# A change to a kernel

A Trainium2 kernel in Tile for eight cores. Each change is traced through the code before it is run; then its result is given, and at the end why.

## The inputs

From the reference program:

~~~python
D_MODEL = 1024
BATCH = 1
SEQ = 1024
DEPTH = 2
CHUNK = 64
HEAD_DIM = 64
N_HEADS = D_MODEL // HEAD_DIM
A_BLOCK = 128
A_GROUP_CH = 128
A_WIDTH = D_MODEL
A_GROUPS = A_WIDTH // A_GROUP_CH
B_HEADS = N_HEADS
IDX_HEADS = 8
IDX_DIM = 64
TOPK_MAX = 256
Q_BLOCK = 128
C_HEADS = N_HEADS
C_KV_HEADS = N_HEADS // 8
WINDOW = 128
WINDOW_CHUNKS = WINDOW // CHUNK
N_BUCKETS = 32
MAX_DISTANCE = 128
D_FF = 4 * D_MODEL
EPS = 1e-6
N_EVEN = (DEPTH + 1) // 2
N_ODD = DEPTH // 2
EVEN_IN_WIDTHS = (A_WIDTH, A_WIDTH, B_HEADS * HEAD_DIM, HEAD_DIM, HEAD_DIM,
                  IDX_HEADS * IDX_DIM, IDX_DIM, IDX_HEADS)
EVEN_OUT_WIDTH = A_WIDTH + B_HEADS * HEAD_DIM
ODD_IN_WIDTH = C_HEADS * HEAD_DIM + 2 * C_KV_HEADS * HEAD_DIM
kernel_name = "hybrid_streaming_gmlp_dsa_swa_block"
_drawn_inputs = setup_float32
def setup_float32(seed: int = 0) -> dict:
    key = jax.random.key(0)
    ks = jax.random.split(key, 16)
    f32 = jnp.float32
    nrm = lambda k, shape, scale: jax.random.normal(k, shape, f32) * scale
    return {
        "x": nrm(ks[0], (BATCH, SEQ, D_MODEL), 1.0),
        "rel_bias": nrm(ks[1], (N_BUCKETS, N_HEADS), 0.5),
        "norm_g": 1.0 + nrm(ks[2], (DEPTH, 4, D_MODEL), 0.05),
        "ffn_w1": nrm(ks[3], (DEPTH, D_MODEL, D_FF), D_MODEL ** -0.5),
        "ffn_w2": nrm(ks[4], (DEPTH, D_FF, D_MODEL), D_FF ** -0.5),
        "ab_w_in": nrm(ks[5], (N_EVEN, D_MODEL, sum(EVEN_IN_WIDTHS)), D_MODEL ** -0.5),
        "ab_w_out": nrm(ks[6], (N_EVEN, EVEN_OUT_WIDTH, D_MODEL), EVEN_OUT_WIDTH ** -0.5),
        "a_w_s": nrm(ks[7], (N_EVEN, A_GROUPS, A_BLOCK, A_BLOCK), A_BLOCK ** -0.5),
        "a_b_s": 1.0 + nrm(ks[8], (N_EVEN, A_GROUPS, A_BLOCK), 0.01),
        "a_ln_g": 1.0 + nrm(ks[9], (N_EVEN, A_WIDTH), 0.05),
        "a_ln_b": nrm(ks[10], (N_EVEN, A_WIDTH), 0.02),
        "c_w_in": nrm(ks[11], (N_ODD, D_MODEL, ODD_IN_WIDTH), D_MODEL ** -0.5),
        "c_w_out": nrm(ks[12], (N_ODD, C_HEADS * HEAD_DIM, D_MODEL), (C_HEADS * HEAD_DIM) ** -0.5),
        "c_sinks": nrm(ks[13], (N_ODD, C_HEADS), 1.0),
    }
def setup_float32(seed=0):
    import zlib
    import numpy as np
    out = dict(_drawn_inputs(seed))
    spreads = {}
    factors = {}
    for name, (base, spread) in spreads.items():
        noise = np.random.default_rng([zlib.crc32(name.encode()), seed]).standard_normal(out[name].shape)
        drawn = base * np.exp(spread * noise) if base else spread * noise
        out[name] = __import__('jax').numpy.asarray(drawn.astype(out[name].dtype))
    for name, factor in factors.items():
        out[name] = (out[name] * factor).astype(out[name].dtype)
    return out
def setup_inputs():
    return {k: jnp.asarray(v).astype(jnp.bfloat16) for k, v in setup_float32(0).items()}
~~~

## The kernel

This version passes the check below. Parts that the changes do not touch are left out, as marked.

~~~python
import math
from contextlib import ExitStack
import ml_dtypes
import numpy as np
import concourse.bass as bass
from concourse import mybir
from concourse.libnrt import PhysicalAddress
from concourse.replica_groups import get_dma_mask_from_physical, logical_to_physical_core_id
BF = mybir.dt.bfloat16
F32 = mybir.dt.float32
ACT = mybir.ActivationFunctionType
ALU = mybir.AluOpType
AX = mybir.AxisListType
NEG = -30000.0
NEG2 = -65536.0
BIG = -1.0e30
EPS = 1e-6
NIT = 8
DEPTH_DMA = 3
GATE = 4
RG = [list(range(8))]
def input_shard_spec():
    return {"x": (None, ("core_a", "core_b", "hbm"), None)}
def _bucket_onehot():
    rel = np.arange(-255, 128)
    n = np.abs(rel)
    nf = np.maximum(n, 1).astype(np.float32)
    large = 8 + (np.log(nf / np.float32(8)) / np.float32(math.log(16.0)) * np.float32(8)).astype(np.int32)
    large = np.minimum(large, 15)
    b = np.where(rel > 0, 16, 0) + np.where(n < 8, n, large)
    oh = np.zeros((32, 384), np.float32)
    oh[b, np.arange(383)] = 1.0
    oh[15, :383] -= 1.0
    return oh.astype(ml_dtypes.bfloat16)
def kernel(tc, ins, outs):
    nc = tc.nc
    out = outs[0]
    bf = lambda a: np.ascontiguousarray(a).astype(ml_dtypes.bfloat16)
    SYNC = mybir.DependencyInfo(mybir.DependencyClass.Sync, mybir.DependencyReason.DATA)
    c_id = nc.inline_tensor(bf(np.concatenate([np.eye(128), np.eye(128)[::-1]], axis=1)), name="c_id")
# ... lines 41 to 54 left out
    vec_d = nc.dram_tensor("vec_d", [16, 384], BF)
    x = ins["x"]
    kpn = lambda w: w.rearrange("(k p) n -> p k n", p=128)
    w3 = kpn(ins["ab_w_in"][0])
    wo3 = kpn(ins["ab_w_out"][0])
# ... lines 60 to 62 left out
    ET = mybir.EngineType
# ... lines 64 to 66 left out
    with es, tc.manual_schedule(engines={ET.PE, ET.Activation, ET.DVE, ET.Pool, ET.SP}):
        pool = lambda name, bufs=1, st=es, **k: st.enter_context(tc.sbuf_pool(name=name, bufs=bufs, **k))
        cp = pool("const")
        ap = pool("act")
        wr = pool("wring", 6)
        psB = es.enter_context(tc.psum_pool(name="psB", bufs=2))
        psC = es.enter_context(tc.psum_pool(name="psC", bufs=2))
        pss = ExitStack()
        es.enter_context(pss)
        psA = pss.enter_context(tc.psum_pool(name="psA", bufs=2))
        ep = pool("early", 1, early)
        rings = [wr] * 6
        state = {"n": 0}
        wdmas = []
        def big():
            return psA.tile([128, 1024], F32, name="big")
        def bank(dt=F32):
            return psB.tile([128, 512 if dt == F32 else 1024], dt, name="bank" + ("f" if dt == F32 else "b"), tag="bank")
        def psmall(dt):
            return psC.tile([128, 1024], dt, name="smallb", tag="small")
        def small():
            return psC.tile([128, 512], F32, name="small", tag="small")
        def wdma(o, i):
            d = nc.sync.dma_start(out=o, in_=i)
            if len(wdmas) >= DEPTH_DMA:
                tc.add_manual_dep(d.ins, wdmas[-DEPTH_DMA].ins.name, SYNC, reason="weight load pacing")
            if state.get("after"):
                state["after"][1] -= 1
                tc.add_manual_dep(d.ins, state["after"][0].ins.name, SYNC, reason="exchange first")
                if not state["after"][1]:
                    state["after"] = None
            wdmas.append(d)
        def load_w(src):
            t = rings[state["n"] % len(rings)].tile([128, 8, 1024], BF, name="w")
            state["n"] += 1
            for k in range(0, 8, 2):
                wdma(t[:, k:k + 2, :], src[:, k:k + 2, :])
            return t
        xt = ap.tile([128, 1024], BF, name="xt")
        nc.sync.dma_start(out=xt[:], in_=x[0])
        mhalf = cp.tile([128, 1], F32, name="mhalf")
        nc.vector.memset(mhalf[:], -0.5)
        junkV = cp.tile([128, 1024], BF, name="junkV")
        heat = cp.tile([128, 256], BF, name="heat")
        nc.vector.memset(heat[:], 0.5)
        warm = cp.tile([128, 1], F32, name="warm")
        nc.scalar.activation(warm[:], mhalf[:], ACT.Gelu)
        ngr = ep.tile([64, 128], BF, name="ngr")
        nc.scalar.dma_start(out=ngr[:], in_=ng.rearrange("l i (k p) -> (l i k) p", p=128))
        rows = cp.tile([4, 1024], BF, name="rows")
        idf = cp.tile([128, 256], BF, name="idf")
        nc.sync.dma_start(out=idf[:], in_=c_id[:, :])
        ident, flip = idf[:, 0:128], idf[:, 128:256]
        widx = ep.tile([128, 8, 712], BF, name="widx", tag="widx")
# ... lines 121 to 124 left out
        onesf = cp.tile([128, 128], F32, name="onesf")
        nc.vector.memset(onesf[:], 1.0)
        mine = ep.tile([128, 322], BF, name="mine")
        nc.vector.memset(mine[:, 320:322], 1.0)
        adm = ep.tile([128, 1024], BF, name="adm")
        nc.vector.memset(adm[:, 896:1024], 0.0)
        nc.vector.memset(adm[0:64, 960:1024], BIG)
        NPW = 4 * NIT + 2
        NPX = NPW + 3
        bnd = ep.tile([128, 3], F32, name="bnd")
        nc.gpsimd.memset(bnd[:, 0:2], 768.0)
        nc.gpsimd.memset(bnd[:, 2:3], 512.0)
        pwt = ep.tile([128, NPX], F32, name="pwt")
        nc.gpsimd.dma_start(out=pwt[:], in_=c_pw[0:1, :].to_broadcast([128, NPX]))
        oh = ep.tile([32, 384], BF, name="oh")
        nc.gpsimd.dma_start(out=oh[:], in_=c_oh[:, :])
        rb = ep.tile([32, 16], BF, name="rb")
        nc.gpsimd.dma_start(out=rb[:], in_=ins["rel_bias"][:, :])
        selt = cp.tile([8, 8, 128], BF, name="selt")
        nc.gpsimd.dma_start(out=selt[:], in_=c_sel.rearrange("a (b c) -> a b c", b=8))
        skb = cp.tile([128, 2, 16], BF, name="skb")
        xg = ExitStack()
        G = ep.tile([128, 15, 322], BF, name="G")
        nc.vector.memset(G[:, 0:7, :], 0.0)
        cc = xg.enter_context(tc.collective(replica_groups=RG, shared_outs=[G[:, 7:15, :]], sems=1))
        junkA = cp.tile([128, 1024], BF, name="junkA")
        def col(name, bufs=2, n=1):
            return cp.tile([128, n], F32, name=name, bufs=bufs)
        def rpow(v):
            r = col("rpow", 3)
            nc.gpsimd.tensor_tensor(out=r[:], in0=v, in1=mhalf[:], op=ALU.pow)
            return r
        def meansq(src, name):
            s = col(name)
            n = src.shape[1]
            nc.scalar.activation(junkA[:, 0:n], src, ACT.Square, scale=1.0 / 32.0, accum_out=s[:])
            return s
        def row_scale(r, p):
            dg = ap.tile([128, 128], F32, name="dg")
            nc.vector.tensor_scalar(out=dg[:], in0=ident, scalar1=r[:], scalar2=None, op0=ALU.mult)
            nc.tensor.matmul(p[:, 0:128], lhsT=onesf[:], rhs=dg[:], start=True, stop=True)
            return p
        def keep_warm(n):
            p = bank()
            for _ in range(n):
                nc.tensor.matmul(p[:, 0:256], lhsT=heat[:, 0:128], rhs=heat[:], start=True, stop=True)
        keep_warm(12)
        ms = meansq(xt[:], "msx")
        vv = col("vv")
        nc.vector.tensor_scalar(out=vv[:], in0=ms[:], scalar1=EPS, scalar2=None, op0=ALU.add)
        gpb = bank(BF)
        nc.tensor.transpose(gpb[:, 0:64], ngr[:], ident[0:64, 0:64])
        gT = cp.tile([128, 64], F32, name="gT")
        nc.vector.tensor_copy(gT[:], gpb[:, 0:64])
        gcol = lambda l, i: gT[:, (l * 4 + i) * 8:(l * 4 + i) * 8 + 8]
        def transpose_half(src, n):
            t = bank(BF)
            for k in range(4):
                nc.tensor.transpose(t[:, k * 128:(k + 1) * 128], src[:, n * 512 + k * 128:n * 512 + (k + 1) * 128], ident)
            return t
        xT = ap.tile([128, 8, 128], BF, name="xT", bufs=2)
        tt = []
        for ks, t in ((range(4), bank(BF)), (range(4, 6), psA.tile([128, 1024], BF, name="ta", tag="big")), (range(6, 8), psA.tile([128, 1024], BF, name="ta", tag="big"))):
            for i_, k in enumerate(ks):
                nc.tensor.transpose(t[:, i_ * 128:(i_ + 1) * 128], xt[:, k * 128:(k + 1) * 128], ident)
            tt.append((ks[0], len(ks), t[:, 0:len(ks) * 128].rearrange("p (k q) -> p k q", q=128)))
        pw_ = small()
        for _ in range(5):
            nc.tensor.matmul(pw_[:, 0:256], lhsT=heat[:, 0:128], rhs=heat[:], start=True, stop=True)
        for k0, nk, t3 in tt:
            if k0 == 6:
                for i_ in range(nk):
                    nc.scalar.activation(xT[:, k0 + i_, :], t3[:, i_, :], ACT.Copy, scale=gcol(0, 0)[:, k0 + i_:k0 + i_ + 1])
            else:
                nc.vector.tensor_tensor(out=xT[:, k0:k0 + nk, :], in0=t3, in1=gcol(0, 0)[:, k0:k0 + nk].unsqueeze(2).to_broadcast([128, nk, 128]), op=ALU.mult)
        r0 = rpow(vv[:])
        pk = small()
        for ks, which, half in ((ks, w_, h_) for ks in (range(4), range(4, 8)) for w_ in range(2) for h_ in range(2)):
# ... lines 203 to 210 left out
        vec = ep.tile([16, 384], BF, name="vec")
        nc.scalar.copy(vec[:], vps[0:16, 0:384])
        rB = ep.tile([128, 128], F32, name="rB0")
# ... lines 214 to 220 left out
        sent = cp.tile([128, 2], F32, name="sent")
        state["after"] = [nc.gpsimd.memset(sent[:, 0:1], 0.0), DEPTH_DMA]
        iqT = ep.tile([128, 4, 128], BF, name="iqT")
        ps = small()
        for k in range(8):
            nc.tensor.matmul(ps[:, 0:8], lhsT=xT[:, k, :], rhs=widx[:, k, 704:712], start=k == 0, stop=k == 7)
        iw = ep.tile([128, 8], F32, name="iw")
        nc.vector.tensor_copy(iw[:], ps[:, 0:8])
        diag = ep.tile([128, 8, 128], BF, name="diag")
        for hh in range(8):
            nc.vector.tensor_scalar(out=diag[:, hh, :], in0=ident, scalar1=iw[:, hh:hh + 1], scalar2=None, op0=ALU.mult)
        gB = {}
        def spread(j, n, p):
            nc.tensor.matmul(p, lhsT=selt[0:4, j, :], rhs=rows[:, n * 512:(n + 1) * 512], start=True, stop=True)
        def gains(j, new):
            ps = [new(), new()]
            gB[j] = cp.tile([128, 1024], BF, name="gB", bufs=2)
            for n in range(2):
                spread(j, n, ps[n][:])
            for n in range(2):
                nc.scalar.copy(gB[j][:, n * 512:(n + 1) * 512], ps[n][:])
# ... lines 242 to 252 left out
        hmt = cp.tile([128, 64], BF, name="hmt")
        nc.sync.dma_start(out=hmt[:], in_=c_hm[0:1, bass.ds(pid * 64, 64)].to_broadcast([128, 64]))
        tc.add_manual_dep(d_.ins, state["after"][0].ins.name, SYNC, reason="exchange first")
        wq_v = load_w(w3[:, :, 1024:2048])
        D = {}
        D["gm"] = gm = ep.tile([128, 5, 1024], BF, name="gm", tag="widx")
# ... lines 259 to 263 left out
        Bt = cp.tile([128, 16, 256], BF, name="Bt")
        nc.sync.dma_start(out=Bt[:], in_=bass.AP(tensor=vec_d[:, :].tensor, offset=0, ap=[[1, 128], [384, 16], [1, 256]]))
        pidv = nc.vector.partition_id()
        ikT = ep.tile([128, 8, 128], BF, name="ikT")
        nc.vector.tensor_copy(ikT[:], G[:, bass.ds(pidv, 8), 128:256])
        xnT = ap.tile([128, 8, 128], BF, name="xT", bufs=2)
        nc.gpsimd.tensor_tensor(out=xnT[:], in0=xT[:], in1=rB[:].unsqueeze(1).to_broadcast([128, 8, 128]), op=ALU.mult)
        wsr = ep.tile([128, 8, 128], BF, name="wsr")
        nc.gpsimd.dma_start(out=wsr[:], in_=ins["a_w_s"][0].rearrange("g t s -> t g s"))
        bsr = ep.tile([8, 128], BF, name="bsr")
# ... lines 274 to 277 left out
        kT = ap.tile([128, 2, 8, 128], BF, name="kT")
# ... lines 279 to 282 left out
        Vx = ap.tile([128, 8, 65], BF, name="Vx")
        nc.gpsimd.tensor_copy(Vx[:], G[:, bass.ds(pidg, 8), 256:321])
        scp = [psA.tile([128, 512], F32, name="scp", tag="big") for _ in range(2)]
        rlt = {}
        mn2 = ep.tile([128, 2], F32, name="mn2")
        mx2 = ep.tile([128, 2], F32, name="mx2")
        mn, mx = (ep.tile([128, 1], F32, name=n_) for n_ in ("mn", "mx"))
        sc = ep.tile([128, 1024], BF, name="sc")
        def iqk(st):
            n, hp = st // 4, st % 4
            rls = rlt[st] = ep.tile([128, 1024], BF, name="rl", bufs=4)
            bs = [bank(), bank()] if st % 2 == 0 else [small(), small()]
            for e in range(2):
                nc.tensor.matmul(bs[e][:], lhsT=iqT[e * 64:e * 64 + 64, hp, :], rhs=ikT[e * 64:e * 64 + 64, n * 4:n * 4 + 4, :], start=True, stop=True)
            nc.scalar.activation(rls[:, 0:512], bs[0][:], ACT.Relu)
            if st in (5, 6):
                nc.scalar.activation(rls[:, 512:1024], bs[1][:], ACT.Relu)
            else:
                nc.vector.tensor_scalar(out=rls[:, 512:1024], in0=bs[1][:], scalar1=0.0, scalar2=None, op0=ALU.max)
        def iacc(st):
            n, hp = st // 4, st % 4
            for e in range(2):
                hh = hp * 2 + e
                nc.tensor.matmul(scp[n][:], lhsT=diag[:, hh, :], rhs=rlt[st][:, e * 512:(e + 1) * 512], start=hh == 0, stop=hh == 7)
        def bracket(n):
            sl = slice(n * 512, (n + 1) * 512)
            nc.vector.tensor_reduce(out=mn2[:, n:n + 1], in_=scp[n][:], axis=AX.X, op=ALU.min)
            nc.vector.tensor_tensor_reduce(out=sc[:, sl], in0=scp[n][:], in1=adm[:, sl], scale=1.0, scalar=-3.0e38, op0=ALU.add, op1=ALU.max, accum_out=mx2[:, n:n + 1])
# ... lines 311 to 318 left out
        wsT = ep.tile([128, 8, 128], BF, name="wsT")
# ... lines 320 to 326 left out
        wd, ab = (ep.tile([128, 1], F32, name=n_) for n_ in ("wd", "ab"))
# ... lines 328 to 333 left out
        sp = ep.tile([128, NPW], F32, name="sp")
        nc.vector.tensor_scalar(out=sp[:], in0=pwt[:, 0:NPW], scalar1=wd[:], scalar2=None, op0=ALU.mult)
        spn = lambda it: sp[:, NIT + 3 * it:min(NIT + 3 * it + 3, NPW)]
        lohi = ep.tile([128, 2], F32, name="lohi")
        lo, hi = lohi[:, 0:1], lohi[:, 1:2]
        def halves():
            return [psA.tile([128, 512], F32, name="half", tag="big") for _ in range(2)]
        def proj(wt, p):
            for n in range(2):
                for k in range(8):
                    nc.tensor.matmul(p[n][:], lhsT=xnT[:, k, :], rhs=wt[:, k, n * 512:(n + 1) * 512], start=k == 0, stop=k == 7)
            return p
        vs = ep.tile([128, 6], F32, name="vs")
        vg = ep.tile([128, 1024], F32, name="vg", tag="f4")
        def f_v(n):
            if n == 0:
                D["vp"] = proj(wq_v, [small(), small()])
            sl = slice(n * 512, (n + 1) * 512)
            nc.scalar.activation(vg[:, sl], D["vp"][n][:], ACT.Gelu, accum_out=vs[:, n:n + 1])
# ... lines 353 to 365 left out
        def f_vh(n):
            sl = slice(n * 512, (n + 1) * 512)
            nc.scalar.activation(D["vh"][:, sl], vg[:, sl], ACT.Identity, scale=D["rv"][:], bias=vs[:, 5:6])
            for i_, op in ((0, ALU.mult), (1, ALU.add)):
                nc.gpsimd.tensor_tensor(out=D["vh"][:, sl], in0=D["vh"][:, sl], in1=D["gm"][:, i_, sl], op=op)
        def f_u(n):
            sl = slice(n * 512, (n + 1) * 512)
            nc.scalar.activation(D["ug"][:, sl], D["up"][n][:], ACT.Gelu)
        qT = ap.tile([128, 8, 128], BF, name="qT", tag="qT")
        qps = []
        def f_um(n):
            D["up"] = proj(wq_u, halves())
        def f_qm(m2):
            keep_warm(8 if m2 == 0 else 2)
            ps = small()
            qps.append(ps)
            for m in range(4):
                c0 = (m2 * 4 + m) * 128
                for k in range(8):
                    nc.tensor.matmul(ps[:, m * 128:(m + 1) * 128], lhsT=wq_q[:, k, c0:c0 + 128], rhs=xnT[:, k, :], start=k == 0, stop=k == 7)
        def f_q(n):
            nc.scalar.activation(qT[:, n * 4:n * 4 + 4, :], qps[n][:].rearrange("p (m q) -> p m q", m=4), ACT.Copy, scale=0.125)
        def f_svm(n):
            D["svp"] = svp = halves()
            for n in range(2):
                nc.tensor.matmul(svp[n][:], lhsT=bsr[:], rhs=selt[0:8, n * 4:n * 4 + 4, :], start=True, stop=False)
                for g in range(4):
                    c0 = (n * 4 + g) * 128
                    nc.tensor.matmul(svp[n][:, g * 128:(g + 1) * 128], lhsT=wsT[:, n * 4 + g, :], rhs=D["vh"][:, c0:c0 + 128], start=False, stop=g == 3)
        def f_sv(n):
            sl = slice(n * 512, (n + 1) * 512)
            nc.scalar.copy(D["sv"][:, sl], D["svp"][n][:])
            nc.gpsimd.tensor_tensor(out=D["sv"][:, sl], in0=D["sv"][:, sl], in1=D["ug"][:, sl], op=ALU.mult)
        aTt = ap.tile([128, 8, 128], BF, name="xT", bufs=2)
        def f_aT(n):
            t = transpose_half(D["sv"], n)
            nc.scalar.copy(aTt[:, n * 4:n * 4 + 4, :], t[:, 0:512].rearrange("p (k q) -> p k q", k=4))
        map_ = []
        def f_mixa(n, ks):
            if ks[0] == 0:
                map_.append(small())
            for k in ks:
                nc.tensor.matmul(map_[n][:], lhsT=aTt[:, k, :], rhs=wo_a[:, k, n * 512:(n + 1) * 512], start=k == 0, stop=k == 7)
        wo_a = load_w(wo3[:, 0:8, :])
        wo_b = load_w(wo3[:, 8:16, :])
        fills = [[(f_v, 0), (f_um, 0)], [(f_v, 1), (f_v2, 0)], [(f_v2, 1)], [(f_vh, 0)], [(f_vh, 1), (f_qm, 0)], [(f_u, 0), (f_u, 1), (f_svm, 0), (f_qm, 1)], [(f_q, 0), (f_sv, 0)], [(f_sv, 1)]]
        for it in range(NIT):
            s = sp[:, it:it + 1]
            last = it == NIT - 1
            cc_ = col("cc_", 2, 3)
            nc.scalar.activation(junkA[:], sc[:], ACT.Sign, bias=tt_[:, 2:3], scale=-1.0, accum_out=cc_[:, 2:3])
            for e in range(2):
                nc.vector.tensor_scalar(out=junkV[:], in0=sc[:], scalar1=tt_[:, e:e + 1], scalar2=None, op0=ALU.is_lt, op1=ALU.add, accum_out=cc_[:, e:e + 1])
            w_ = 2 if last else 3
            bb_, ee, dd = col("bb_", 2, 3), col("ee", 2, 3), col("dd")
            nc.vector.tensor_scalar(out=bb_[:, 0:w_], in0=spn(it + 1), scalar1=tt_[:, 0:1], scalar2=None, op0=ALU.add)
            nc.vector.scalar_tensor_tensor(out=ee[:], in0=cc_[:], scalar=1.0, in1=bnd[:], op0=ALU.mult, op1=ALU.is_le, accum_out=dd[:])
            tt_ = lohi if last else col("tt_", 2, 3)
            nc.vector.scalar_tensor_tensor(out=tt_[:], in0=s.to_broadcast([128, w_]), scalar=dd[:], in1=bb_[:, 0:w_], op0=ALU.mult, op1=ALU.add)
            for f, n in fills[it]:
                f(n)
        Lt, mlt = {}, {}
        def dsa_qk(hh):
            L = Lt[hh] = big()
            for n in range(2):
                nc.tensor.matmul(L[:, n * 512:(n + 1) * 512], lhsT=qT[:, hh // 2, :], rhs=kT[:, hh % 2, n * 4:n * 4 + 4, :], start=True, stop=n == 0)
            nc.tensor.matmul(L[:, 768:1024], lhsT=flip, rhs=Bt[:, hh, :], start=False, stop=True)
        nsel = ep.tile([128, 1], F32, name="nsel")
        nc.scalar.activation(junkA[:], sc[:], ACT.Sign, bias=hi, scale=-1.0, accum_out=nsel[:])
        f_q(1)
        f_aT(0)
        f_aT(1)
        dsa_qk(0)
        dsa_qk(1)
        nc.scalar.activation(warm[:], mhalf[:], ACT.Exp)
        f_mixa(0, range(8))
        f_mixa(1, range(8))
        mixa = ap.tile([128, 1024], BF, name="mixa", tag="mixa")
        nc.scalar.copy(mixa[:, 0:512], map_[0][:])
        aa = ep.tile([128, 1024], BF, name="rl", bufs=4)
        nc.vector.tensor_scalar(out=aa[:], in0=sc[:], scalar1=hi, scalar2=NEG2, op0=ALU.is_lt, op1=ALU.mult)
        bb = ep.tile([128, 1024], BF, name="rl", bufs=4)
        nc.vector.tensor_scalar(out=bb[:], in0=sc[:], scalar1=lo, scalar2=NEG2, op0=ALU.is_lt, op1=ALU.mult)
        kk = ep.tile([128, 1], F32, name="kk")
        nc.vector.tensor_scalar(out=kk[:], in0=nsel[:], scalar1=-0.5 * NEG2, scalar2=(256 - 512 + 0.25) * -NEG2, op0=ALU.mult, op1=ALU.add)
        pf = ep.tile([128, 1024], BF, name="rl", bufs=4)
        nc.vector.tensor_tensor_scan(out=pf[:], data0=aa[:], data1=bb[:], initial=kk[:], op0=ALU.add, op1=ALU.subtract)
        madd = ap.tile([128, 1024], BF, name="madd", tag="madd")
        nc.vector.tensor_tensor(out=madd[:], in0=pf[:], in1=bb[:], op=ALU.min)
        nc.vector.tensor_tensor(out=madd[:], in0=madd[:], in1=aa[:], op=ALU.max)
        sink = cp.tile([128, 16], F32, name="sink")
        nc.gpsimd.tensor_sub(sink[:], skb[:, 0, :], skb[:, 1, :])
        nsink = cp.tile([128, 16], F32, name="nsink")
# ... lines 459 to 464 left out
        bo = ap.tile([128, 1024], BF, name="bo")
        bT = ap.tile([128, 8, 128], BF, name="xT", bufs=2)
        Pt, PTt = {}, {}
        def dsa_ml(hh):
            ml = at.tile([128, 1024], F32, name="ml")
            nmx = col("nmx", 4)
            nc.vector.tensor_tensor_reduce(out=ml[:], in0=Lt[hh][:], in1=madd[:], scale=-1.0, scalar=3.0e38, op0=ALU.add, op1=ALU.min, accum_out=nmx[:])
            mlt[hh] = (ml, nmx)
        def dsa_exp(hh):
            ml, nmx = mlt[hh]
            P = Pt[hh] = at.tile([128, 1024], BF, name="P")
            nc.scalar.activation(P[:], ml[:], ACT.Exp, bias=nmx[:], scale=-1.0)
        def dsa_t(hh):
            tp = bank(BF)
            for b in range(8):
                nc.tensor.transpose(tp[:, b * 128:(b + 1) * 128], Pt[hh][:, b * 128:(b + 1) * 128], ident)
            PT = PTt[hh] = at.tile([128, 1024], BF, name="PT")
            if hh % 2 == 0 and hh < 14:
                nc.scalar.copy(PT[:], tp[:])
            else:
                nc.vector.tensor_copy(PT[:], tp[:])
        ovs = {}
        def dsa_pv(hh):
            hq, j = hh // 4, hh % 4
            if j == 0:
                ovs[hq] = small()
            ov = ovs[hq]
            for b in range(8):
                nc.tensor.matmul(ov[:, j * 65:j * 65 + 65], lhsT=PTt[hh][:, b * 128:(b + 1) * 128], rhs=Vx[:, b, :], start=b == 0, stop=b == 7)
            if j == 3:
                o3 = ov[:, 0:260].rearrange("p (j d) -> p j d", j=4)
                rc = col("rc", 2, 4)
                nc.vector.reciprocal(rc[:].unsqueeze(2), o3[:, :, 64:65])
                nc.vector.tensor_tensor(out=bo[:, hq * 256:(hq + 1) * 256].rearrange("p (j d) -> p j d", j=4), in0=o3[:, :, 0:64], in1=rc[:].unsqueeze(2).to_broadcast([128, 4, 64]), op=ALU.mult)
        def dsa_bT(hq):
            tb = bank(BF)
            for k in range(2):
                nc.tensor.transpose(tb[:, k * 128:(k + 1) * 128], bo[:, hq * 256 + k * 128:hq * 256 + (k + 1) * 128], ident)
            nc.scalar.copy(bT[:, hq * 2:hq * 2 + 2, :], tb[:, 0:256].rearrange("p (k q) -> p k q", k=2))
        mp = []
        def wo_b_part(n, ks):
            if ks[0] == 0:
                mp.append(psA.tile([128, 512], F32, name="mph", tag="big"))
                nc.tensor.matmul(mp[n][:], lhsT=ident, rhs=mixa[:, n * 512:(n + 1) * 512], start=True, stop=False)
            for k in ks:
                nc.tensor.matmul(mp[n][:], lhsT=bT[:, k, :], rhs=wo_b[:, k, n * 512:(n + 1) * 512], start=False, stop=k == 7)
        for hh in range(2):
            dsa_ml(hh)
            dsa_exp(hh)
        for hh in range(16):
# ... lines 515 to 520 left out
            if hh < 14:
                dsa_exp(hh + 2)
            if hh % 4 == 3 and hh > 4:
                dsa_bT(hh // 4 - 1)
            if hh == 14:
# ... lines 526 to 539 left out
        attn.close()
        lp = pool("late", 1, es, reuse_waits="tile")
        def post(ps_, gb, extra, fill=None, warm_n=12):
            tg = lp.tile([128, 1024], F32, name="tg", tag="f4", bufs=2)
            a = meansq(ps_[0][:], "pA")
            b = meansq(ps_[1][:], "pB")
            def gain(n):
                sl = slice(n * 512, (n + 1) * 512)
                nc.vector.tensor_tensor(out=tg[:, sl], in0=ps_[n][:], in1=gb[:, sl], op=ALU.mult)
            gain(0)
            vv = col("vv")
            nc.vector.scalar_tensor_tensor(out=vv[:], in0=a[:], scalar=extra, in1=b[:], op0=ALU.add, op1=ALU.add)
            r = rpow(vv[:])
            gain(1)
            if fill:
                fill()
            keep_warm(warm_n)
            return tg, r
        def residual_T(tg, r, h, g, early_ms=False):
            xb = ap.tile([128, 1024], BF, name="xbf")
            dst = ap.tile([128, 8, 128], BF, name="xT", bufs=2)
            tt = []
            ms = lambda: (meansq(xb[:, 0:512], "mA"), meansq(xb[:, 512:1024], "mB"))
            for n in range(2):
                sl = slice(n * 512, (n + 1) * 512)
                nc.vector.scalar_tensor_tensor(out=xb[:, sl], in0=tg[:, sl], scalar=r[:], in1=h[:, sl], op0=ALU.mult, op1=ALU.add)
                for m in range(2):
                    t = (bank if n == 0 else psmall)(BF)
                    ks = [4 * n + 2 * m, 4 * n + 2 * m + 1]
                    for i_, k in enumerate(ks):
                        nc.tensor.transpose(t[:, i_ * 128:(i_ + 1) * 128], xb[:, k * 128:(k + 1) * 128], ident)
                    tt.append((t, ks))
            me = col("me")
            def mean():
                a, b = ms()
                return lambda: nc.vector.scalar_tensor_tensor(out=me[:], in0=a[:], scalar=EPS, in1=b[:], op0=ALU.add, op1=ALU.add)
            if early_ms:
                fin = mean()
            for t, ks in tt:
                if ks[0] == 4 and early_ms:
                    fin()
                nk = len(ks)
                t3 = t[:, 0:nk * 128].rearrange("p (k q) -> p k q", k=nk)
                if ks[0] in (0, 4) and not early_ms:
                    for i_, k in enumerate(ks):
                        nc.scalar.activation(dst[:, k, :], t3[:, i_, :], ACT.Copy, scale=g[:, k:k + 1])
                else:
                    nc.vector.tensor_tensor(out=dst[:, ks[0]:ks[0] + nk, :], in0=t3, in1=g[:, ks[0]:ks[0] + nk].unsqueeze(2).to_broadcast([128, nk, 128]), op=ALU.mult)
            if not early_ms:
                mean()()
            h2 = ap.tile([128, 1024], F32, name="h", bufs=2)
            return h2, dst, me
        def residual(h2, tg, r, h):
            nc.vector.scalar_tensor_tensor(out=h2[:], in0=tg[:], scalar=r[:], in1=h[:], op0=ALU.mult, op1=ALU.add)
        def ffn(xT, w1, w2, side=()):
            fp = [small(), small()]
            hts = {}
            def up(j, parts=(range(8),)):
                b_ = bank()
                for ks, m in ((ks, m) for ks in parts for m in range(4)):
                    c0 = (j % 2) * 512 + m * 128
                    for k in ks:
                        nc.tensor.matmul(b_[:, m * 128:(m + 1) * 128], lhsT=w1[j // 2][:, k, c0:c0 + 128], rhs=xT[:, k, :], start=k == 0 and (m == 0 or len(parts) == 1), stop=k == 7, skip_group_check=len(parts) > 1)
                rl = lp.tile([128, 512], F32, name="frl", tag="f4", bufs=2)
                nc.vector.tensor_scalar(out=rl[:], in0=b_[:], scalar1=0.0, scalar2=None, op0=ALU.max)
                hT = hts[j] = lp.tile([128, 516], BF, name="hT", tag="b2", bufs=6)
                nc.scalar.activation(hT[:, 0:512], rl[:], ACT.Square)
            def down(j):
                for n in range(2):
                    for m in range(4):
                        kt = j * 4 + m
                        nc.tensor.matmul(fp[n][:], lhsT=hts[j][:, m * 128:(m + 1) * 128], rhs=w2[kt // 8][:, kt % 8, n * 512:(n + 1) * 512], start=kt == 0, stop=kt == 31)
            up(0, (range(4), range(4, 8)))
            for j in range(8):
                if j < 7:
                    up(j + 1)
                if j < len(side):
                    side[j]()
                down(j)
            return fp
        def ffn_weights(l):
            w1, w2 = [], []
            for j in range(4):
                w1.append(load_w(kpn(ins["ffn_w1"][l])[:, :, j * 1024:(j + 1) * 1024]))
                w2.append(load_w(kpn(ins["ffn_w2"][l])[:, j * 8:(j + 1) * 8, :]))
            return w1, w2
        def ffn_eps(me):
            e4 = col("e4")
            nc.vector.scalar_tensor_tensor(out=e4[:], in0=me[:], scalar=EPS, in1=me[:], op0=ALU.mult, op1=ALU.mult)
            return e4
        tg, r = post(mp, gB[0], EPS, lambda: gains(1, small))
        pss.close()
        psD = es.enter_context(tc.psum_pool(name="psD", bufs=4, reuse_waits="tile"))
        one = lambda: psD.tile([128, 512], F32, name="one")
        w1, w2 = ffn_weights(0)
        h, xT, me = residual_T(tg, r, xt, gcol(0, 2))
        residual(h, tg, r, xt)
        e4 = ffn_eps(me)
        Bc = lp.tile([128, 16, 128], BF, name="Bc")
        nc.gpsimd.tensor_copy(Bc[0:64, :, :], Bt[0:64, :, 128:256])
        nc.gpsimd.tensor_copy(Bc[64:128, :, 0:64], Bt[64:128, :, 128:192])
        nc.gpsimd.tensor_tensor(out=Bc[64:128, :, 64:128], in0=Bt[64:128, :, 64:128], in1=hmt[64:128, :].unsqueeze(1).to_broadcast([64, 16, 64]), op=ALU.add)
        mine2 = lp.tile([128, 258], BF, name="mine2")
        v3 = mine2[:, 128:258].rearrange("p (j d) -> p j d", j=2)
        nc.gpsimd.memset(v3[:, :, 64:65], 1.0)
        G2 = lp.tile([128, 9, 258], BF, name="G2")
        nc.gpsimd.memset(G2[:, 0, :], 0.0)
        fp = ffn(xT, w1, w2)
        wk = ap.tile([128, 8, 128], BF, name="wk", tag="madd")
        wdma(wk[:], c3[:, :, 1024:1152])
        wv = ap.tile([128, 8, 128], BF, name="wv", tag="mixa")
        wdma(wv[:], c3[:, :, 1152:1280])
        wcq = load_w(c3[:, :, 0:1024])
        wco = load_w(co3)
        late_w = len(wdmas)
        w1, w2 = ffn_weights(1)
        late_pieces = wdmas[late_w:]
        cc = xg.enter_context(tc.collective(replica_groups=RG, shared_outs=[G2[:, 1:9, :]], sems=1))
        Ls = []
        def bias_logits():
            for g in range(4):
                Ls.append(one())
                nc.tensor.matmul(Ls[g][:], lhsT=flip, rhs=Bc[:, (g // 2) * 8 + g % 2:(g // 2) * 8 + 8:2, :], start=True, stop=True)
        tg, r = post(fp, gB[1], e4[:], bias_logits, 9)
        hp_ = h
        h, xT, me = residual_T(tg, r, hp_, gcol(1, 0), True)
        r2 = rpow(me[:])
        pk = small()
        for ks in (range(4), range(4, 8)):
            for k in ks:
                nc.tensor.matmul(pk[:, 0:128], lhsT=wk[:, k, :], rhs=xT[:, k, :], start=k == 0, stop=k == 7, skip_group_check=True)
            for k in ks:
                nc.tensor.matmul(pk[:, 128:256], lhsT=xT[:, k, :], rhs=wv[:, k, :], start=False, stop=k == 7, skip_group_check=True)
        qT2 = ap.tile([128, 8, 128], BF, name="qT2", tag="qT")
        def q_proj(kv, ps):
            for m in range(4):
                for k in range(8):
                    nc.tensor.matmul(ps[:, m * 128:(m + 1) * 128], lhsT=wcq[:, k, (kv * 4 + m) * 128:(kv * 4 + m + 1) * 128], rhs=xT[:, k, :], start=k == 0, stop=k == 7)
        def q_evac(kv, ps):
            nc.vector.scalar_tensor_tensor(out=qT2[:, kv * 4:kv * 4 + 4, :], in0=ps[:].rearrange("p (m q) -> p m q", m=4), scalar=0.125, in1=rB[:].unsqueeze(1).to_broadcast([128, 4, 128]), op0=ALU.mult, op1=ALU.mult)
        pq = [small(), bank()]
        rps = row_scale(r2, pq[1])
        q_proj(0, pq[0])
        rB = lp.tile([128, 128], F32, name="rB")
        nc.vector.tensor_copy(rB[:], rps[:, 0:128])
        nc.scalar.activation(v3[:, :, 0:64], pk[:, 128:256].rearrange("p (j d) -> p j d", j=2), ACT.Copy, scale=r2[:])
        m3 = mine2[:, 0:128].rearrange("p (j c) -> p j c", j=2)
        for kv in range(2):
            for half in range(2):
                mlast = nc.vector.tensor_tensor(out=m3[half * 64:half * 64 + 64, kv, :], in0=pk[kv * 64:kv * 64 + 64, 64:128], in1=rB[kv * 64:kv * 64 + 64, 64:128], op=ALU.mult)
        (recv,) = cc.sems
        inc = cc.remote_dma_broadcast_einops(G2[:, 1:9, :], mine2[:], remote_sem=recv, repeat="R p f -> S p R f")
        cc.wait_inc(recv, inc, acquire=[G2[:, 1:9, :]])
        xg.close()
        mlast = nc.gpsimd.memset(sent[:, 1:2], 0.0)
        for d in late_pieces[GATE:GATE + DEPTH_DMA]:
            tc.add_manual_dep(d.ins, mlast.ins.name, SYNC, reason="exchange first")
        pq[1] = bank()
        q_proj(1, pq[1])
        kdA = lp.tile([128, 2, 128], BF, name="kdA")
        kdB = lp.tile([128, 2, 128], BF, name="kdB")
        for kv in range(2):
            for half in range(2):
                nc.vector.tensor_tensor(out=kdA[half * 64:half * 64 + 64, kv, 0:64], in0=pk[kv * 64:kv * 64 + 64, 0:64], in1=rB[kv * 64:kv * 64 + 64, 0:64], op=ALU.mult)
        q_evac(0, pq[0])
        nc.gpsimd.tensor_copy(kdB[:, :, 0:64], kdA[:, :, 0:64])
        nc.gpsimd.tensor_copy(kdB[:, :, 64:128], m3)
        Va = lp.tile([128, 130], BF, name="Va")
        nc.gpsimd.tensor_copy(Va[0:64, :], mine2[0:64, 128:258])
        def swa_qk(kv, c, kk_):
            for j in range(4):
                for par in range(2):
                    o = par * 64
                    nc.tensor.matmul(Ls[kv * 2 + par][c * 64:c * 64 + 64, j * 128:(j + 1) * 128], lhsT=qT2[o:o + 64, kv * 4 + j, c * 64:c * 64 + 64], rhs=kk_[o:o + 64, kv, :], start=False, stop=True, skip_group_check=True)
        swa_qk(0, 1, kdB)
        nc.vector.tensor_copy(kdA[:, :, 64:128], G2[:, bass.ds(pidv, 1), 0:128].rearrange("p a (j c) -> p (a j) c", j=2))
        nc.gpsimd.tensor_copy(Va[64:128, :], G2[64:128, bass.ds(pidg, 1), 128:258].rearrange("p a c -> p (a c)"))
        q_evac(1, pq[1])
        swa_qk(0, 0, kdA)
        gains(2, small)
        swa_qk(1, 1, kdB)
        swa_qk(1, 0, kdA)
        keep_warm(10)
        bo2 = ap.tile([128, 1024], BF, name="bo")
        b4 = bo2[:].rearrange("p (h d) -> p h d", d=64)
        skp, nskp = (t[:].rearrange("p (v j a) -> p v a j", v=2, a=2) for t in (sink, nsink))
        L3 = [L[:].rearrange("p (j c) -> p j c", j=4) for L in Ls]
        pes, PTs, oo, sbs = {}, {}, {}, {}
        def swa_max(g):
            kv, par = g // 2, g % 2
            mx4 = col("mx4", 4, 4)
            nc.vector.tensor_reduce(out=mx4[:], in_=L3[g], axis=AX.X, op=ALU.max)
            pe = pes[g] = lp.tile([128, 516], BF, name="pe", tag="b2", bufs=6)
            nm, sd = col("nm", 4, 4), col("sd", 4, 4)
            nc.vector.scalar_tensor_tensor(out=nm[:], in0=mx4[:], scalar=-1.0, in1=nskp[:, kv, par], op0=ALU.mult, op1=ALU.min)
            nc.vector.tensor_tensor(out=sd[:], in0=skp[:, kv, par], in1=nm[:], op=ALU.add)
            sbs[g] = (nm, sd)
        def swa_exp(g):
            pe = pes[g]
            nm, sd = sbs[g]
            for j in range(4):
                nc.scalar.activation(pe[:, j * 128:(j + 1) * 128], L3[g][:, j, :], ACT.Exp, bias=nm[:, j:j + 1])
            nc.scalar.activation(pe[:, 512:516], sd[:], ACT.Exp)
        def swa_t(g):
            tp = bank(BF)
            for j in range(4 if g else 0):
                nc.tensor.transpose(tp[:, 512 + j * 128:640 + j * 128], ident, ident)
            for j in range(4):
                nc.tensor.transpose(tp[:, j * 128:(j + 1) * 128], pes[g][:, j * 128:(j + 1) * 128], ident)
            PT = PTs[g] = lp.tile([128, 516], BF, name="PT2", tag="b2", bufs=6)
            if g == 0:
                nc.vector.tensor_copy(PT[:, 0:512], tp[:, 0:512])
            else:
                nc.scalar.copy(PT[:, 0:512], tp[:, 0:512])
        def swa_pv(g):
            kv, PT = g // 2, PTs[g]
            ov = oo[g] = small() if g < 2 else one()
            for j in range(4):
                c0 = j * 128
                nc.tensor.matmul(ov[0:64, j * 65:(j + 1) * 65], lhsT=PT[:, c0:c0 + 64], rhs=Va[:, kv * 65:kv * 65 + 65], start=True, stop=True)
                nc.tensor.matmul(ov[64:128, j * 65:(j + 1) * 65], lhsT=PT[:, c0 + 64:c0 + 128], rhs=mine2[:, 128 + kv * 65:193 + kv * 65], start=True, stop=True)
        def swa_o(g):
            kv, par = g // 2, g % 2
            o3 = oo[g][:, 0:260].rearrange("p (j d) -> p j d", j=4)
            den = col("den", 2, 4)
            nc.vector.tensor_tensor(out=den[:].unsqueeze(2), in0=o3[:, :, 64:65], in1=pes[g][:, 512:516].unsqueeze(2), op=ALU.add)
            nc.vector.reciprocal(den[:], den[:])
            nc.vector.tensor_tensor(out=b4[:, kv * 8 + par:kv * 8 + 8:2, :], in0=o3[:, :, 0:64], in1=den[:].unsqueeze(2).to_broadcast([128, 4, 64]), op=ALU.mult)
        bT = ap.tile([128, 8, 128], BF, name="xT", bufs=2)
        def swa_bT(kv):
            t = transpose_half(bo2[:], kv)
            t3 = t[:, 0:512].rearrange("p (k q) -> p k q", k=4)
            if kv == 0:
                nc.scalar.copy(bT[:, 0:4, :], t3)
            else:
                nc.vector.tensor_copy(bT[:, 4:8, :], t3)
        for g in range(3):
            swa_max(g)
        swa_exp(0)
        swa_exp(1)
        swa_t(0)
        swa_max(3)
        swa_t(1)
        swa_pv(0)
        swa_exp(2)
        swa_o(0)
        swa_pv(1)
        swa_exp(3)
        swa_t(2)
        swa_o(1)
        swa_t(3)
        swa_bT(0)
        swa_pv(2)
        swa_o(2)
        swa_pv(3)
        mp = [one(), one()]
        def wo_part(kv, n):
            for k in range(kv * 4, kv * 4 + 4):
                nc.tensor.matmul(mp[n][:], lhsT=bT[:, k, :], rhs=wco[:, k, n * 512:(n + 1) * 512], start=k == 0, stop=k == 7)
        swa_o(3)
        wo_part(0, 0)
        swa_bT(1)
        residual(h, tg, r, hp_)
        wo_part(0, 1)
        wo_part(1, 0)
        wo_part(1, 1)
        tg, r = post(mp, gB[2], EPS, lambda: gains(3, one))
        hp_ = h
        h, xT, me = residual_T(tg, r, hp_, gcol(1, 2))
        residual(h, tg, r, hp_)
        e4 = ffn_eps(me)
        fp = ffn(xT, w1, w2)
        every = wr.tile([128, 8, 1024], BF, name="w")
        nc.gpsimd.memset(every[:], 0.0)
        o3 = out[0].rearrange("(r p) f -> p r f", p=128)
        with tc.collective(replica_groups=RG, shared_outs=[every[:]], sems=2) as cc:
            tg, r = post(fp, gB[3], e4[:])
            ho = ap.tile([128, 1024], BF, name="xbf")
            for n in range(2):
                sl = slice(n * 512, (n + 1) * 512)
                nc.vector.scalar_tensor_tensor(out=ho[:, sl], in0=tg[:, sl], scalar=r[:], in1=h[:, sl], op0=ALU.mult, op1=ALU.add)
            for arm in tc.SwitchCoreId([ET.Pool], n=128):
                rank = arm.logical % 8
                phys = lambda r_: logical_to_physical_core_id(arm.logical - rank + r_, arm.node_id_4)
                to = PhysicalAddress.from_phys(phys(0), node_id=arm.node_id_4)
                masks = [get_dma_mask_from_physical(phys(r_), phys(0)) for r_ in range(1, 8)]
# ... lines 826 to 829 left out
                else:
                    cc.wait_entry_barrier(synchronizes=[every[:]])
                    for n in range(2):
                        cc.wait_inc(cc.sems[n], sum(bin(m).count("1") for m in masks), acquire=[every[:, :, n * 512:(n + 1) * 512]])
        nc.sync.dma_start(out=o3[:, 0, :], in_=ho[:])
        for n in range(2):
            sl = slice(n * 512, (n + 1) * 512)
            nc.sync.dma_start(out=o3[:, 1:8, sl], in_=every[:, 1:8, sl])
~~~

## The check

Each version is built for the chip and then run in the instruction-level simulator with its race detector on. The run must end, and the outputs must be finite and agree with the reference within bounds. A version can fail by a data race, a semaphore race, a deadlock, NaN or inf, wrong values, a read of memory that it has not written, or a refusal by the build. The simulator fills memory that was never written with NaN and refuses most reads of bytes that still belong to an earlier tile. Tile gives a tile its slot at its first write; tiles of one tag take their slots in the order in which the code first writes them, while other ready work may be reordered; a deadlock over slots is found when the kernel is built.

## Change 1, to the kernel above

~~~diff
--- before.py
+++ after.py
@@ -17,7 +17,7 @@
 EPS = 1e-6
 NIT = 8
 DEPTH_DMA = 3
-GATE = 4
+GATE = 3
 RG = [list(range(8))]
 def input_shard_spec():
     return {"x": (None, ("core_a", "core_b", "hbm"), None)}
@@ -580,7 +580,7 @@
                     fin()
                 nk = len(ks)
                 t3 = t[:, 0:nk * 128].rearrange("p (k q) -> p k q", k=nk)
-                if ks[0] in (0, 4) and not early_ms:
+                if ks[0] == 6 and early_ms or ks[0] in (0, 4) and not early_ms:
                     for i_, k in enumerate(ks):
                         nc.scalar.activation(dst[:, k, :], t3[:, i_, :], ACT.Copy, scale=g[:, k:k + 1])
                 else:
@@ -660,29 +660,35 @@
             for g in range(4):
                 Ls.append(one())
                 nc.tensor.matmul(Ls[g][:], lhsT=flip, rhs=Bc[:, (g // 2) * 8 + g % 2:(g // 2) * 8 + 8:2, :], start=True, stop=True)
-        tg, r = post(fp, gB[1], e4[:], bias_logits, 9)
+        tg, r = post(fp, gB[1], e4[:], lambda: (gains(2, bank), bias_logits()), 5)
         hp_ = h
         h, xT, me = residual_T(tg, r, hp_, gcol(1, 0), True)
         r2 = rpow(me[:])
-        pk = small()
-        for ks in (range(4), range(4, 8)):
+        pk, pv_ = small(), bank()
+        def kv_k(ks):
             for k in ks:
-                nc.tensor.matmul(pk[:, 0:128], lhsT=wk[:, k, :], rhs=xT[:, k, :], start=k == 0, stop=k == 7, skip_group_check=True)
+                nc.tensor.matmul(pk[:, 0:128], lhsT=wk[:, k, :], rhs=xT[:, k, :], start=k == 0, stop=k == 7)
+        def kv_v(ks):
             for k in ks:
-                nc.tensor.matmul(pk[:, 128:256], lhsT=xT[:, k, :], rhs=wv[:, k, :], start=False, stop=k == 7, skip_group_check=True)
+                nc.tensor.matmul(pv_[:, 0:128], lhsT=xT[:, k, :], rhs=wv[:, k, :], start=k == 0, stop=k == 7)
+        kv_k(range(4))
+        kv_v(range(4))
+        kv_k(range(4, 8))
         qT2 = ap.tile([128, 8, 128], BF, name="qT2", tag="qT")
-        def q_proj(kv, ps):
-            for m in range(4):
+        def q_proj(kv, ps, ms=range(4)):
+            for i_, m in enumerate(ms):
                 for k in range(8):
-                    nc.tensor.matmul(ps[:, m * 128:(m + 1) * 128], lhsT=wcq[:, k, (kv * 4 + m) * 128:(kv * 4 + m + 1) * 128], rhs=xT[:, k, :], start=k == 0, stop=k == 7)
-        def q_evac(kv, ps):
-            nc.vector.scalar_tensor_tensor(out=qT2[:, kv * 4:kv * 4 + 4, :], in0=ps[:].rearrange("p (m q) -> p m q", m=4), scalar=0.125, in1=rB[:].unsqueeze(1).to_broadcast([128, 4, 128]), op0=ALU.mult, op1=ALU.mult)
+                    nc.tensor.matmul(ps[:, i_ * 128:(i_ + 1) * 128], lhsT=wcq[:, k, (kv * 4 + m) * 128:(kv * 4 + m + 1) * 128], rhs=xT[:, k, :], start=k == 0, stop=k == 7)
+        def q_evac(kv, ps, ms=range(4)):
+            n, m0 = len(ms), kv * 4 + ms[0]
+            nc.vector.scalar_tensor_tensor(out=qT2[:, m0:m0 + n, :], in0=ps[:, 0:n * 128].rearrange("p (m q) -> p m q", m=n), scalar=0.125, in1=rB[:].unsqueeze(1).to_broadcast([128, n, 128]), op0=ALU.mult, op1=ALU.mult)
         pq = [small(), bank()]
         rps = row_scale(r2, pq[1])
+        kv_v(range(4, 8))
         q_proj(0, pq[0])
         rB = lp.tile([128, 128], F32, name="rB")
         nc.vector.tensor_copy(rB[:], rps[:, 0:128])
-        nc.scalar.activation(v3[:, :, 0:64], pk[:, 128:256].rearrange("p (j d) -> p j d", j=2), ACT.Copy, scale=r2[:])
+        nc.scalar.activation(v3[:, :, 0:64], pv_[:, 0:128].rearrange("p (j d) -> p j d", j=2), ACT.Copy, scale=r2[:])
         m3 = mine2[:, 0:128].rearrange("p (j c) -> p j c", j=2)
         for kv in range(2):
             for half in range(2):
@@ -694,8 +700,8 @@
         mlast = nc.gpsimd.memset(sent[:, 1:2], 0.0)
         for d in late_pieces[GATE:GATE + DEPTH_DMA]:
             tc.add_manual_dep(d.ins, mlast.ins.name, SYNC, reason="exchange first")
-        pq[1] = bank()
-        q_proj(1, pq[1])
+        pq1 = [bank(), bank()]
+        q_proj(1, pq1[0], range(2))
         kdA = lp.tile([128, 2, 128], BF, name="kdA")
         kdB = lp.tile([128, 2, 128], BF, name="kdB")
         for kv in range(2):
@@ -706,40 +712,45 @@
         nc.gpsimd.tensor_copy(kdB[:, :, 64:128], m3)
         Va = lp.tile([128, 130], BF, name="Va")
         nc.gpsimd.tensor_copy(Va[0:64, :], mine2[0:64, 128:258])
-        def swa_qk(kv, c, kk_):
-            for j in range(4):
+        def swa_qk(kv, c, kk_, js=range(4)):
+            for j in js:
                 for par in range(2):
                     o = par * 64
                     nc.tensor.matmul(Ls[kv * 2 + par][c * 64:c * 64 + 64, j * 128:(j + 1) * 128], lhsT=qT2[o:o + 64, kv * 4 + j, c * 64:c * 64 + 64], rhs=kk_[o:o + 64, kv, :], start=False, stop=True, skip_group_check=True)
         swa_qk(0, 1, kdB)
         nc.vector.tensor_copy(kdA[:, :, 64:128], G2[:, bass.ds(pidv, 1), 0:128].rearrange("p a (j c) -> p (a j) c", j=2))
         nc.gpsimd.tensor_copy(Va[64:128, :], G2[64:128, bass.ds(pidg, 1), 128:258].rearrange("p a c -> p (a c)"))
-        q_evac(1, pq[1])
+        q_evac(1, pq1[0], range(2))
         swa_qk(0, 0, kdA)
-        gains(2, small)
-        swa_qk(1, 1, kdB)
-        swa_qk(1, 0, kdA)
-        keep_warm(10)
+        q_proj(1, pq1[1], range(2, 4))
+        for js in (range(2), range(2, 4)):
+            swa_qk(1, 1, kdB, js)
+            swa_qk(1, 0, kdA, js)
+        keep_warm(4)
         bo2 = ap.tile([128, 1024], BF, name="bo")
         b4 = bo2[:].rearrange("p (h d) -> p h d", d=64)
         skp, nskp = (t[:].rearrange("p (v j a) -> p v a j", v=2, a=2) for t in (sink, nsink))
         L3 = [L[:].rearrange("p (j c) -> p j c", j=4) for L in Ls]
-        pes, PTs, oo, sbs = {}, {}, {}, {}
+        pes, PTs, oo, sbs, sdd, sde = {}, {}, {}, {}, {}, {}
         def swa_max(g):
             kv, par = g // 2, g % 2
             mx4 = col("mx4", 4, 4)
             nc.vector.tensor_reduce(out=mx4[:], in_=L3[g], axis=AX.X, op=ALU.max)
-            pe = pes[g] = lp.tile([128, 516], BF, name="pe", tag="b2", bufs=6)
-            nm, sd = col("nm", 4, 4), col("sd", 4, 4)
+            pes[g] = lp.tile([128, 516], BF, name="pe", tag="b2", bufs=6)
+            if par == 0:
+                sdd[kv] = col("sd", 2, 8)
+            nm, sd = col("nm", 4, 4), sdd[kv][:, par * 4:par * 4 + 4]
             nc.vector.scalar_tensor_tensor(out=nm[:], in0=mx4[:], scalar=-1.0, in1=nskp[:, kv, par], op0=ALU.mult, op1=ALU.min)
-            nc.vector.tensor_tensor(out=sd[:], in0=skp[:, kv, par], in1=nm[:], op=ALU.add)
-            sbs[g] = (nm, sd)
+            nc.vector.tensor_tensor(out=sd, in0=skp[:, kv, par], in1=nm[:], op=ALU.add)
+            sbs[g] = nm
         def swa_exp(g):
             pe = pes[g]
-            nm, sd = sbs[g]
+            nm = sbs[g]
             for j in range(4):
                 nc.scalar.activation(pe[:, j * 128:(j + 1) * 128], L3[g][:, j, :], ACT.Exp, bias=nm[:, j:j + 1])
-            nc.scalar.activation(pe[:, 512:516], sd[:], ACT.Exp)
+        def swa_sink(kv):
+            sde[kv] = col("sde", 2, 8)
+            nc.scalar.activation(sde[kv][:], sdd[kv][:], ACT.Exp)
         def swa_t(g):
             tp = bank(BF)
             for j in range(4 if g else 0):
@@ -747,7 +758,7 @@
             for j in range(4):
                 nc.tensor.transpose(tp[:, j * 128:(j + 1) * 128], pes[g][:, j * 128:(j + 1) * 128], ident)
             PT = PTs[g] = lp.tile([128, 516], BF, name="PT2", tag="b2", bufs=6)
-            if g == 0:
+            if g < 3:
                 nc.vector.tensor_copy(PT[:, 0:512], tp[:, 0:512])
             else:
                 nc.scalar.copy(PT[:, 0:512], tp[:, 0:512])
@@ -762,7 +773,7 @@
             kv, par = g // 2, g % 2
             o3 = oo[g][:, 0:260].rearrange("p (j d) -> p j d", j=4)
             den = col("den", 2, 4)
-            nc.vector.tensor_tensor(out=den[:].unsqueeze(2), in0=o3[:, :, 64:65], in1=pes[g][:, 512:516].unsqueeze(2), op=ALU.add)
+            nc.vector.tensor_tensor(out=den[:].unsqueeze(2), in0=o3[:, :, 64:65], in1=sde[kv][:, par * 4:par * 4 + 4].unsqueeze(2), op=ALU.add)
             nc.vector.reciprocal(den[:], den[:])
             nc.vector.tensor_tensor(out=b4[:, kv * 8 + par:kv * 8 + 8:2, :], in0=o3[:, :, 0:64], in1=den[:].unsqueeze(2).to_broadcast([128, 4, 64]), op=ALU.mult)
         bT = ap.tile([128, 8, 128], BF, name="xT", bufs=2)
@@ -773,31 +784,35 @@
                 nc.scalar.copy(bT[:, 0:4, :], t3)
             else:
                 nc.vector.tensor_copy(bT[:, 4:8, :], t3)
-        for g in range(3):
-            swa_max(g)
+        swa_max(0)
+        swa_max(1)
+        q_evac(1, pq1[1], range(2, 4))
+        swa_max(2)
         swa_exp(0)
         swa_exp(1)
+        swa_sink(0)
+        swa_exp(2)
         swa_t(0)
         swa_max(3)
+        swa_sink(1)
+        swa_exp(3)
+        swa_pv(0)
         swa_t(1)
-        swa_pv(0)
-        swa_exp(2)
+        swa_pv(1)
         swa_o(0)
-        swa_pv(1)
-        swa_exp(3)
         swa_t(2)
         swa_o(1)
+        swa_pv(2)
+        swa_bT(0)
+        swa_o(2)
         swa_t(3)
-        swa_bT(0)
-        swa_pv(2)
-        swa_o(2)
         swa_pv(3)
         mp = [one(), one()]
         def wo_part(kv, n):
             for k in range(kv * 4, kv * 4 + 4):
                 nc.tensor.matmul(mp[n][:], lhsT=bT[:, k, :], rhs=wco[:, k, n * 512:(n + 1) * 512], start=k == 0, stop=k == 7)
+        wo_part(0, 0)
         swa_o(3)
-        wo_part(0, 0)
         swa_bT(1)
         residual(h, tg, r, hp_)
         wo_part(0, 1)
~~~

### Trace

1. The diff, hunk by hunk.
 - `GATE` 4→3: the gated weight pieces become `late_pieces[3:6]`.
 - `residual_T`: with `early_ms`, the `ks[0] == 6` pair is evacuated by ScalarE instead of VectorE.
 - `post(fp, gB[1], ...)`: the fill runs `gains(2, bank)`, then `bias_logits`; `keep_warm` is 5. The later `gains(2, small)` goes.
 - K/V projection: V moves from `pk[:, 128:256]` to `pv_`, a tile of tag "bank"; its second half follows `row_scale`.
 - `q_proj`, `q_evac`, `swa_qk` take a subset of m or j. `pq1` is two "bank" tiles holding two m each.
 - `swa_max/exp/sink`: sink exponentials move from `pe[:, 512:516]` to `sde[kv]`, [128, 8].
 - `swa_t`: g 1 and 2 evacuate on VectorE. `swa_o` reads `sde`.
 - The closing order of calls changes, with `q_evac(1, pq1[1], range(2, 4))` between `swa_max(1)` and `swa_max(2)`.

2. GATE. Does gating a piece earlier block something that `mlast` needs? The pieces are from `ffn_weights(1)`, issued on `nc.sync` after `wk`, `wv`, `wcq` and `wco`. `mlast` is a `nc.gpsimd.memset` after the exchange. The exchange's inputs `mine2` come from `wk`, `wv`, `xT` and `rB`, whose loads precede `late_pieces[0]`. Nothing before `mlast` needs piece 3. No cycle shows here.

3. `residual_T`. For `early_ms` the pairs start at 0, 2, 4, 6. Pairs 0, 2 and 4 go to VectorE, pair 6 to ScalarE as two Copies with `scale=g[:, k:k+1]`, k = 6, 7. The last two transposes lie in two separate `psmall` tiles, so ScalarE and VectorE read different banks. `fin()` still runs at `ks[0] == 4`, after `mean()`. All eight columns of `dst` are written once. Closed.

4. `gains(2, bank)` early. Does `gB[2]` overwrite a live gain? `gB` has two buffers; `gB[2]` takes the slot of `gB[0]`, last read in the first `post`. `gB[1]` is read by `gain(0)` and `gain(1)`, in the other slot. `gB[3]` comes in the third `post`, after `gB[1]`. Both matmul outputs are 512 F32 columns, one bank each, copied by ScalarE. Closed.

5. Tag "bank", two slots. First writes, in order: gains (two); `keep_warm`; residual tiles (two); `pv_`; `pq[1]`; `pq1[0]`; `pq1[1]`; `keep_warm(4)`. `pv_` is freed by the `v3` activation, which needs `kv_v(range(4, 8))`, issued before `q_proj(1, pq1[0], range(2))`. `pq[1]` is freed by the `rB` copy. `pq1[0]` is freed by its `q_evac`, traced before `keep_warm(4)`. `pq1[1]` is freed by the late `q_evac`, before `swa_t(0)` asks. No slot cycle among these.

6. K/V groups. `pk` and `pv_` are now in different banks, each with `start=k == 0`. The PSUM page of the Trainium skill says a starting matmul clears written-bits only in its own bank and the quadrants written, so the interleaved `row_scale` into `pq[1]`, a third tile, does not cut the open group in `pv_`. Without `skip_group_check` there is one open group per bank. Closed.

7. `q_proj(1, pq1[0], range(2))`: `i_` = 0, 1 fill columns 0–255 with heads' m = 0, 1. `q_evac(1, pq1[0], range(2))`: n = 2, m0 = 4, so `qT2[:, 4:6, :]` is written from `ps[:, 0:256]`. `q_evac(0, pq[0])` writes `qT2[:, 0:4, :]`. So at this point `qT2[:, 6:8, :]` has no writer. Shapes agree: [128, 2, 128] on each side.

8. Who writes `qT2[:, 6:8, :]` before its first read? The only writer is `q_evac(1, pq1[1], range(2, 4))`: m0 = 4 + 2 = 6, n = 2. The readers are in
 `for js in (range(2), range(2, 4)):` / `swa_qk(1, 1, kdB, js)` / `swa_qk(1, 0, kdA, js)`,
 with `lhsT=qT2[o:o + 64, kv * 4 + j, c * 64:c * 64 + 64]`. First trip, js = 0, 1: slots 4 and 5, written in step 7. Second trip, js = 2, 3: slots 6 and 7, for c = 1 then c = 0 and o = 0, 64. That makes 8 matmuls.
 The loop stands before `keep_warm(4)`; the evacuation stands after `swa_max(0)` and `swa_max(1)`, much further down.

9. Could the tracked dependency reverse that order? Dependencies are taken from the access history as each instruction is traced. When the eight matmuls are traced, the history of `qT2[:, 6:8, :]` under this tile has no write, so no RAW edge to the evacuation exists. When the evacuation is traced, the earlier reads give it a WAR edge: it must wait for those matmuls. The reads therefore run before the only write.
 What do the bytes hold? `qT2` has `tag="qT"` in `ap`, with one buffer, shared with `qT = ap.tile([128, 8, 128], BF, name="qT", tag="qT")`, the layer-0 tile of equal shape. Slots 6 and 7 still carry that earlier tile's q. No line between clears them. The simulator refuses most reads of bytes that still belong to an earlier tile.

10. `swa_sink`. `sdd[kv]` is [128, 8]; halves 0:4 and 4:8 are written by `swa_max(2kv)` and `swa_max(2kv+1)`. `swa_sink(0)` follows maxes 0 and 1, `swa_sink(1)` follows maxes 2 and 3. `swa_o` reads `sde[kv]` after each. Closed.

11. Tag "b2", six slots, in order pe0, pe1, pe2, PT0, pe3, PT1, PT2, PT3. PT2 can take the slot of pe0, last read in `swa_t(0)`; PT3 can take that of PT0, last read in `swa_pv(0)`. Both are earlier. The `one` tiles of `swa_pv(2)` and `swa_pv(3)` follow the exps of L0 and L1, and `mp` follows those of L2 and L3. `wo_part(0, 0)` reads `bT[:, 0:4, :]` from `swa_bT(0)`, which stands before it; `b4` heads 0–7 come from `swa_o(0)` and `swa_o(1)`, ahead of `swa_bT(0)`. Closed.

12. Weighing. The one fault is step 8's: a misplaced evacuation that leaves two head-pair slots of `qT2` unwritten when the scores read them. It is certain on every schedule, because the only edge forces read before write. Were the read let through, old q values would give wrong logits for heads 12–15, but the refused read is met first. The expected failure is a read of data still belonging to another tile.

Verdict before the run: it reads memory that it has not written, or goes out of bounds (chance of passing: 4 in 100).

### Result

The version read memory that it had not written, or went out of bounds.

~~~text
concourse.bass_interp.WorkerFailure: Worker process crashed during simulation: 1 (exit code 1), 2 (exit code 1), 3 (exit code 1), 4 (exit code 1), 5 (exit code 1), 6 (exit code 1), 7 (exit code 1), 8 (exit code 1)
Worker 1 raised RuntimeError: Attempt to read data for sbuf tensor qT2_1909 (id: 260) accessed memory that's potentially conflicting with
- qT_484 (line 374, id: 72)
(The other workers' errors are in this exception's `raised`, and on stderr.)
~~~

## Trying a fix

Steps 8 and 9 found this fault. The message's `qT2_1909` (id 260) is the `qT2` tile whose columns 6 and 7 the second score trip reads unwritten; `qT_484` (id 72) is the earlier tile of tag "qT". The scores must follow the evacuation.

~~~diff
--- before.py
+++ after.py
@@ -724,7 +724,6 @@
         swa_qk(0, 0, kdA)
         q_proj(1, pq1[1], range(2, 4))
-        for js in (range(2), range(2, 4)):
-            swa_qk(1, 1, kdB, js)
-            swa_qk(1, 0, kdA, js)
+        swa_qk(1, 1, kdB, range(2))
+        swa_qk(1, 0, kdA, range(2))
         keep_warm(4)
         bo2 = ap.tile([128, 1024], BF, name="bo")
@@ -788,4 +787,6 @@
         swa_max(1)
         q_evac(1, pq1[1], range(2, 4))
+        swa_qk(1, 1, kdB, range(2, 4))
+        swa_qk(1, 0, kdA, range(2, 4))
         swa_max(2)
         swa_exp(0)
~~~

Each read of `qT2[:, 6:8, :]` now follows its write, and `swa_max(2)` still follows all scores it needs. The evacuation waits only for `pq1[1]` and for maxes of `Ls[0]` and `Ls[1]`, whose scores are issued earlier, so no cycle appears. `keep_warm(4)` takes the slot of `pq1[0]`, already read. The "b2" and "one" orders stay as traced. A second fault in the reordered tail remains possible, but the counts argue against it. Chance of passing: 87 in 100.

The patched version passed the check.

The run confirms that the patched order passes the whole check; the patched version was not run on a chip. The patch cures the fault: the second trip's reads now depend on their write. It gives up the unbroken run of scores before `keep_warm(4)` and keeps the late evacuation. By the code, moving `q_evac(1, pq1[1], range(2, 4))` up, ahead of the second trip of scores, would mend it too; that version was not run. No run tested the other hunks alone.

## Why change 1 failed

The rule, from the check's text and the message, is that most reads of an earlier tile's bytes are refused, this one among them. Before the change, `q_evac(1, pq[1])` filled slots 4 to 7 ahead of `swa_qk(1, 1, kdB)`, which protected every later read of them.

By the code, a chip would be harmed too (not run): nothing clears those bytes, so layer-0 q would enter the logits of heads 12 to 15.

The trace in hindsight. The forecast was right. Steps 8 and 9 decided it.

Step 3 is false in "The last two transposes lie in two separate `psmall` tiles". The last two, k = 6 and 7, share one tile; the last two pairs, (4, 5) and (6, 7), lie in separate tiles. ScalarE still reads a different tile from VectorE, so the step's conclusion stands.

The trace named no second fault. The pass of the patched version shows that this check finds no fault in the rest of the change, including the lower `GATE` (still three gated pieces, starting one piece earlier), the separate `pv_` group and the "bank" and "b2" rotations.

To carry over. When a change splits one evacuation into parts, list for every slice of the destination its writer and its first reader in traced order; a reader traced before the writer gets no wait for it and reads what the slot held before, be it an earlier tile's bytes or memory never written.
